# A change to a kernel

A Trainium2 kernel in raw Bass. Each change is traced through the code before it is run; then its result is given, and at the end why.

## The inputs

From the reference program:

~~~python
D_MODEL = 1024
BATCH = 1
SEQ = 128
DEPTH = 1
DEC_BATCH = 1
DEC_SEQ = 1024
PAST_LEN = 128
GRID_W = 64
GLA_HEADS = 4
GLA_KEY = D_MODEL // 2
GLA_VAL = D_MODEL
GLA_DK = GLA_KEY // GLA_HEADS
GLA_DV = GLA_VAL // GLA_HEADS
GATE_RANK = 16
GLA_TAU = 16.0
GLA_CHUNK = 64
S5_WIDTH = D_MODEL
S5_GROUP = 16
S5_GROUPS = S5_WIDTH // S5_GROUP
S5_STATE = 64
S5_CHUNK = 128
LRU_WIDTH = 3 * D_MODEL // 2
LRU_BLOCK = 128
LRU_BLOCKS = LRU_WIDTH // LRU_BLOCK
LRU_CONV = 4
LRU_C = 8.0
MLP_HIDDEN = 4 * D_MODEL
ALPHA = (2.0 * DEPTH) ** 0.25
BETA = (8.0 * DEPTH) ** -0.25
IN_WIDTHS = (GLA_KEY, GLA_KEY, GLA_VAL, GLA_VAL, 2 * GATE_RANK, S5_WIDTH, LRU_WIDTH, LRU_WIDTH, 3 * D_MODEL)
IN_COLS = sum(IN_WIDTHS)
kernel_name = "hybrid_gla_s5_rglru_flow_step"
F32 = jnp.float32
~~~

The reference program's inputs, by name, type and shape:

~~~text
x_prompt: float32 [1, 128, 1024]
x_sample: float32 [1, 1024, 1024]
state_gla: float32 [1, 1, 2, 4, 128, 256]
state_s5_re: float32 [1, 1, 2, 64, 64]
state_s5_im: float32 [1, 1, 2, 64, 64]
state_lru: float32 [1, 1, 2, 1536]
c: float32 [1, 1024]
c_ctx: float32 [1024]
w_ada: float32 [1, 1024, 6144]
b_ada: float32 [1, 6144]
w_in: float32 [1, 1024, 10272]
gla_w_gate: float32 [1, 2, 16, 512]
gla_b_gate: float32 [1, 2, 512]
gla_norm_g: float32 [1, 1024]
s5_lam_re: float32 [1, 2, 64, 64]
s5_lam_im: float32 [1, 2, 64, 64]
s5_log_step: float32 [1, 2, 64]
s5_b_re: float32 [1, 64, 64, 16]
s5_b_im: float32 [1, 64, 64, 16]
s5_c_re: float32 [1, 64, 16, 64]
s5_c_im: float32 [1, 64, 16, 64]
s5_d: float32 [1, 1024]
s5_w_glu: float32 [1, 1024, 1024]
lru_conv_w: float32 [1, 4, 1536]
lru_conv_b: float32 [1, 1536]
lru_w_a: float32 [1, 2, 12, 128, 128]
lru_b_a: float32 [1, 2, 1536]
lru_w_i: float32 [1, 2, 12, 128, 128]
lru_b_i: float32 [1, 2, 1536]
lru_lam: float32 [1, 2, 1536]
w_br_gla: float32 [1, 1024, 1024]
w_br_s5: float32 [1, 1024, 1024]
w_br_lru: float32 [1, 1536, 1024]
w_out: float32 [1, 1024, 1024]
ln1_g: float32 [1, 1024]
ln1_b: float32 [1, 1024]
ln2_g: float32 [1, 1024]
ln2_b: float32 [1, 1024]
w_mlp_in: float32 [1, 1024, 4096]
w_mlp_out: float32 [1, 4096, 1024]
~~~

## The kernel

This version passes the check below. Parts that the changes do not touch are left out, as marked.

~~~python
from contextlib import ExitStack
import numpy as np
import concourse.bass as bass
from concourse import mybir
F32 = mybir.dt.float32
F32R = mybir.dt.float32r
I32 = mybir.dt.int32
ALU = mybir.AluOpType
ACT = mybir.ActivationFunctionType
P = 128
D = 1024
KD = D // P
# ... lines 13 to 15 left out
NB = 3
BW = T // NB
# ... lines 18 to 21 left out
HEADS = 4
# ... lines 23 to 26 left out
GCH = 64
NPAIR = T // P
# ... lines 29 to 53 left out
    def __init__(self, eng, sem, i=0, per=0):
        self.eng, self.sem, self.base, self.per, self.n = eng, sem, i * per, per, 0
# ... lines 56 to 73 left out
class Core:
    def __init__(self, nc, ctx, dram):
        self.nc, self.ctx, self.dram = nc, ctx, dram
# ... lines 77 to 80 left out
    def sem(self, name):
        self.sems.append(self.nc.alloc_semaphore(name=f"stage{self.stage}_{name}"))
        return self.sems[-1]
# ... lines 84 to 87 left out
class Stream:
    def __init__(self, core, ctx, name, raw_width=UW):
# ... lines 90 to 94 left out
        self.lo = [ctx.enter_context(nc.sbuf_tensor(f"{name}_lo{s}", [P, UW], F32R)) for s in range(2)]
# ... lines 96 to 105 left out
    def load(self, sync, u, par, src, width=UW):
        sync.wait_ge(self.split_done, u + 1)
        sync.dma_start(self.raw[par][:, 0:width], src).then_inc(self.raw_in[par], 16)
# ... lines 109 to 146 left out
def modulate_and_lru(core, hhi, hlo, mod):
    nc, dram = core.nc, core.dram
    with ExitStack() as ctx:
# ... lines 150 to 152 left out
        def sem(name):
            return core.sem(name)
        NSR, NSC = 4, 5
# ... lines 156 to 188 left out
        at = [sb(f"at{d}", [P, T]) for d in range(2)]
# ... lines 190 to 208 left out
        NLATE = 6 * KD - NMOD1
        LATE_BANK = (3, 4, 7)
        with nc.Block() as block:
# ... lines 212 to 240 left out
                def store_y(i):
                    sync.wait_ge(y_done, i + 1)
                    sync.dma_start(dram["y_lru"][i + 1], y[:]).then_inc(y_out, 16)
# ... lines 244 to 313 left out
                def band(u, b, out, a=NLATE):
                    cols = slice(b * BW, (b + 1) * BW)
                    if a < NLATE:
                        part = late(a)
                    if b == 0:
                        pe.wait_ge(S.split_done, u + 3)
                    for k in range(KD):
                        w = slice(k * P, (k + 1) * P)
                        for n, (wts, r) in enumerate(((S.hi, hhi), (S.hi, hlo), (S.lo, hhi))):
                            mm = pe.matmul(out, wts[u % 2][:, w], r[:, k, cols],
                                           start=(k == 0 and n == 0), stop=(k == KD - 1 and n == 2))
                        if a < NLATE:
                            ins = pe.matmul(part[k][0], part[k][1], part[k][2], start=(k == 0), stop=(k == KD - 1))
                    if a < NLATE:
                        ins.then_inc(ada_used, 1)
                    return mm
# ... lines 330 to 487 left out
            def _(dve):
# ... lines 489 to 553 left out
                def modulation():
# ... lines 555 to 574 left out
                    for n in range(NB * KD + 1):
                        if n < NB * KD:
# ... lines 577 to 581 left out
                            for c, x0, x1 in parts:
                                ins = dve.tensor_scalar(h[n % 4][:, x0 - lo:x1 - lo], x[:, k, x0:x1], mod[:, KD + k, c:c + 1],
# ... lines 584 to 615 left out
def gla(core, hhi, hlo):
    nc, dram = core.nc, core.dram
    with ExitStack() as ctx:
# ... lines 619 to 621 left out
        def sem(name):
            return core.sem(name)
# ... lines 624 to 632 left out
        vt = sb("vt", [P, NPAIR, DV])
# ... lines 634 to 640 left out
        ident = sb("ident", [P, P])
        ones = sb("ones", [P, P])
        run = sb("run", [P, T], mybir.dt.bfloat16)
        kep = [sb(f"kep{s}", [P, BW]) for s in range(2)]
        osum = sb("osum", [P, BW])
        osq = [sb(f"osq{s}", [P, 2, BW]) for s in range(2)]
        scale = sb("gla_scale", [P, BW])
# ... lines 648 to 716 stand in the diff
            d, n = STEPS[s]
            if c == 0 and n == 0:
                return None
            if c == 0 and STEPS[s - 1][1] == 0:
                return cached[d]
            return state[(2 * s + c) % 6]
        def end_state(s, c):
            d, n = STEPS[s]
# ... lines 725 to 735 left out
        with nc.Block() as block:
            @block.sync
            def _(sync):
                sync.sem_inc(S.split_done, 2)
                def load(u):
                    S.load(sync, u, u % 2, dram["gla_units"][u])
                def load_cached(h):
                    if h:
                        sync.wait_ge(o_mm, NSTEP * (h - 1) + NPAIR + 2)
                    for d in range(2):
                        sync.dma_start(cached[d][:], dram["state_gla"][HEADS * d + h]).then_inc(state_in, 16)
# ... lines 747 to 755 stand in the diff
                load(1)
                sync.dma_start(keep[:], dram["keep"]).then_inc(small_in, 16)
                sync.dma_start(ident[:], dram["ident"]).then_inc(small_in, 16)
                load_cached(0)
# ... lines 760 to 782 stand in the diff
            def _(pool):
                pool.memset(ones[:], 1.0 / DV).then_inc(const_done, 1)
                pool.memset(eps[:], 1e-5).then_inc(const_done, 1)
                for d in range(2):
                    for s in range(2):
                        pool.memset(probs[d][s][:], 0.0).then_inc(const_done, 1)
                for u in range(len(UNITS)):
                    S.split_lo(pool, u, u % 2)
            @block.tensor
            def _(pe):
                def band(n):
                    u, b = divmod(n, NB)
                    if b == 0:
                        pe.wait_ge(S.split_done, u + 3)
                    if n >= 2:
                        pe.wait_ge(band_free, n - 1)
                    out = core.bank[n % 2][:, 0:BW]
                    cols = slice(b * BW, (b + 1) * BW)
                    for kk in range(KD):
                        w = slice(kk * P, (kk + 1) * P)
                        for x, (wts, r) in enumerate(((S.hi, hhi), (S.hi, hlo), (S.lo, hhi))):
                            mm = pe.matmul(out, wts[u % 2][:, w], r[:, kk, cols],
                                           start=(kk == 0 and x == 0), stop=(kk == KD - 1 and x == 2))
                    mm.then_inc(band_mm, 1)
                def item(key):
                    kind, h, d, x = key
                    n = ITEM[key]
                    if n >= 2:
                        on_dve, count = FREED[n - 2]
                        pe.wait_ge(free_dve if on_dve else free_act, count)
                    out = core.bank[6 + n % 2]
                    cols = slice(x * BW, (x + 1) * BW)
                    if kind == "gate":
                        mm = pe.matmul(out[:, 0:BW], wgate[32 * d:32 * d + RANK, h, :], glr[32 * d:32 * d + RANK, cols],
# ... lines 817 to 836 stand in the diff
                    d, n = STEPS[s]
                    cols = slice(n * P, (n + 1) * P)
                    if g >= 2:
                        pe.wait_ge(st_done, g - 1)
# ... lines 841 to 849 stand in the diff
                        if end_state(s, c) is None:
                            continue
                        half = c if d == 0 else 1 - c
                        rows = slice(GCH * half, GCH * half + GCH)
                        mm = pe.matmul(update_psum(s, c), kt[d][rows, n, :], vt[rows, n, :], start=True, stop=True)
                    mm.then_inc(sc_mm, 1)
                def outputs(h, s):
                    g = NSTEP * h + s
# ... lines 858 to 862 left out
                    for w in range(2):
                        out = out_psum(s)[:, w * P:(w + 1) * P]
                        vc = slice(w * P, (w + 1) * P)
                        mm = pe.matmul(out, vt[:, n, vc], probs[d][s % 2][:], start=True, stop=not inter)
                        for c in inter:
                            half = c if d == 0 else 1 - c
                            t0 = n * P + half * GCH
                            mm = pe.matmul(out[:, half * GCH:(half + 1) * GCH], start_state(s, c)[:, vc],
                                           qd[d][:, t0:t0 + GCH], start=False, stop=(c == inter[-1]))
                    mm.then_inc(o_mm, 1)
                pe.wait_ge(const_done, 6)
                for n in range(NB):
                    band(n)
                pe.wait_ge(band_free, NB)
                pe.wait_ge(small_in, 64)
                for key in PRE_GATES:
                    item(key)
                for n in range(NB, 4 * NB):
# ... lines 881 to 909 stand in the diff
                def unit_hi(u):
                    if u < len(UNITS):
# ... lines 912 to 914 left out
                def evac_band(n):
                    u, b = divmod(n, NB)
                    kind, h, w = UNITS[u]
                    cols = slice(b * BW, (b + 1) * BW)
                    src = core.bank[n % 2][:, 0:BW]
                    act.wait_ge(band_mm, n + 1)
                    if kind == "glr":
# ... lines 922 to 936 stand in the diff
                            act.wait_ge(rm_done, m - 1)
                        ins = act.activation(rr[m % 2][:], src, ACT.Silu)
                    ins.then_inc(band_free, 1)
                    if b == NB - 1:
                        unit_hi(u + 2)
                def evac_item(key):
                    kind, h, d, x = key
# ... lines 944 to 947 left out
                    if kind == "gate":
                        if h and x == 0:
                            act.wait_ge(o_mm, NSTEP * (h - 1) + NPAIR * (d + 1))
                        ins = act.activation(qd[d][:, x * BW:(x + 1) * BW], src[:, 0:BW], ACT.Identity,
                                             bias=params[:, h, d:d + 1])
                    elif kind == "key":
# ... lines 954 to 956 left out
                        ins = act.activation(kt[d][:, NB * y:NB * y + NB, :],
                                             src[:, 0:BW].rearrange("p (n m) -> p n m", n=NB), ACT.Copy)
                    elif kind == "var":
                        if NB * h + x:
                            act.wait_ge(gm_done, NB * h + x)
                        st(act.activation(scale[:], src[:, 0:BW], ACT.Ln, bias=eps[:, 0:1]))
                        act.sem_inc(free_act, 1)
# ... lines 964 to 973 stand in the diff
                    act.wait_ge(free_act, FREED[ITEM["gate", h, d, NB - 1]][1])
                    st(act.activation(ki[d][:], qd[d][:], ACT.Abs))
                    st(act.activation(ki[d][:], ki[d][:], ACT.Exp, scale=-1.0))
                    act.activation(ki[d][:], ki[d][:], ACT.Ln, bias=1.0).then_inc(ln_done, 1)
                def decays(h, d):
                    act.wait_ge(cum_done, 2 * h + d + 1)
                    st(act.activation(qd[d][:], ki[d][:], ACT.Exp, scale=1.0 / GLA_TAU))
                    act.activation(ki[d][:], ki[d][:], ACT.Exp, scale=-1.0 / GLA_TAU).then_inc(ec_done, 1)
                def square(h, b):
                    act.wait_ge(sub_done, NB * h + b + 1)
# ... lines 984 to 990 stand in the diff
                act.wait_ge(small_in, 64)
                for n in range(NB):
                    evac_band(n)
                for key in PRE_GATES:
                    evac_item(key)
                log_gates(0, 0)
                for n in range(NB, 3 * NB):
                    evac_band(n)
                decays(0, 0)
                for n in range(3 * NB, 4 * NB):
# ... lines 1001 to 1035 stand in the diff
                def forget(h, d):
                    dve.wait_ge(ln_done, 2 * h + d + 1)
                    st(dve.scalar_tensor_tensor(qd[d][:], qd[d][:], 0.0, ki[d][:], ALU.min, ALU.subtract))
                def accumulate(h, d):
                    a, c = qd[d][:], ki[d][:]
                    if d:
                        a, c = rev(a), rev(c)
                    dve.tensor_tensor_scan(c, run[:], a, 0.0, ALU.mult, ALU.add).then_inc(cum_done, 1)
                def keys(h, d):
                    dve.wait_ge(band_free, NB * UNITS.index(("k", h, 0)) + NB)
                    dve.wait_ge(ec_done, 2 * h + d + 1)
# ... lines 1047 to 1052 stand in the diff
                        g, y = divmod(m - 2, NB)
# ... lines 1054 to 1060 stand in the diff
                def queries(h, d):
                    dve.tensor_tensor(qd[d][:], q[:], qd[d][:], ALU.mult).then_inc(gated, 1)
# ... lines 1063 to 1070 stand in the diff
                        dve.tensor_copy(ov, psum).then_inc(o_done, 1)
                    else:
                        dve.tensor_tensor(ov, ov, psum, ALU.add).then_inc(o_done, 1)
                def advance(h, s):
                    g = NSTEP * h + s
                    d, n = STEPS[s]
# ... lines 1077 to 1082 left out
                    for c in range(2):
# ... lines 1084 to 1090 left out
                        if src is None:
# ... lines 1092 to 1094 left out
                                                        update_psum(s, c), ALU.mult, ALU.add))
                    st.sync()
                    dve.sem_inc(st_done, 1)
# ... lines 1098 to 1107 stand in the diff
                    ov = band_of(h, b)
                    dve.tensor_tensor(osum[:], ov[:, 0], ov[:, 1], ALU.add).then_inc(os_done, 1)
                def centre(h, b):
                    key = ("mean", h, 0, b)
                    dve.wait_ge(item_mm, ITEM[key] + 1)
                    mean = item_bank(key)[:, 0:BW].unsqueeze(1).to_broadcast([P, 2, BW])
                    ins = dve.tensor_tensor(band_of(h, b), band_of(h, b), mean, ALU.subtract)
                    ins.then_inc(free_dve, 1)
                    dve.wait_ge(free_dve, FREED[ITEM[key]][1])
# ... lines 1117 to 1140 stand in the diff
                dve.wait_ge(const_done, 6)
                forget(0, 0)
                accumulate(0, 0)
                keys(0, 0)
                ended(0, 0, 0)
                ended(0, 0, 1)
                queries(0, 0)
                ended(0, 0, 2)
                for h in range(HEADS):
                    for s in range(NSTEP):
                        advance(h, s)
                        if s:
# ... lines 1153 to 1209 stand in the diff
KW = SCH * S5I
def s5_and_gates(core, hhi, hlo):
    nc, dram = core.nc, core.dram
    with ExitStack() as ctx:
# ... lines 1214 to 1216 left out
        def sem(name):
            return core.sem(name)
        H1, H2 = slice(0, S5P), slice(S5P, P)
        UNITS_U, UNITS_G = KD, 3 * KD
        UNITS = UNITS_U + UNITS_G
        BANDS_U = NB * UNITS_U
        LEAD = 12
        LAST = NBT
# ... lines 1225 to 1235 left out
        ident = sb("s5_ident", [P, P])
        gate = [sb(f"gate{s}", [P, T]) for s in range(2)]
        up = [g[:].rearrange("p (s c) -> p s c", s=SCH) for g in gate]
        with ExitStack() as early:
# ... lines 1240 to 1248 left out
            sq = tmp_sb("phsq", [P, 2, GROUPS])
# ... lines 1250 to 1285 left out
        tab_in, y_out = [tab_in0, tab_in1], [y_out0, y_out1]
# ... lines 1287 to 1461 left out
                def band(n):
                    u, b = divmod(n, NB)
                    par = u % 2
                    if b == 0:
                        pe.wait_ge(S.split_done, u + 3)
                    if n >= 2:
                        pe.wait_ge(band_free, n - 1)
                    out = core.bank[n % 2][:, 0:BW]
                    cols = slice(b * BW, (b + 1) * BW)
                    for k in range(KD):
                        w = slice(k * P, (k + 1) * P)
                        for x, (wts, r) in enumerate(((S.hi, hhi), (S.hi, hlo), (S.lo, hhi))):
                            mm = pe.matmul(out, wts[par][:, w], r[:, k, cols],
                                           start=(k == 0 and x == 0), stop=(k == KD - 1 and x == 2))
                    mm.then_inc(band_done, 1)
                def item(k):
                    if k >= 2:
                        pe.wait_ge(item_free, k - 1)
                    return core.bank[2 + k % 2]
# ... lines 1481 to 1885 left out
def merge(core, mod, x1, xsum):
    nc, dram = core.nc, core.dram
    with ExitStack() as ctx:
# ... lines 1889 to 1891 left out
        def sem(name):
            return core.sem(name)
        USED0 = 9
        GLU, LRU, GLA_, S5_, OUT = range(5)
        ORDER = [list(range(8)), [8, 9, 10, 11, 0, 1, 2, 3, 4, 5, 6, 7], [8, 9, 10, 11, 0, 1, 2, 3],
# ... lines 1897 to 1911 left out
        y_out = [sem(f"y_out{s}") for s in range(2)]
# ... lines 1913 to 1929 left out
        def fill_act(act, n, src=None, slot=None, f=None):
# ... lines 1931 to 1944 left out
        def fill_dve(dve, n, src=None, slot=None, f=None):
# ... lines 1946 to 2150 left out
def layer_norm(core, x, xsum, gain, bias, name, store=None):
    nc, dram = core.nc, core.dram
# ... lines 2153 to 2156 left out
        def sem(n):
            return core.sem(f"{name}_{n}")
        ones = sb("ones", [P, P])
        eps = sb("eps", [P, 1])
        g, be = sb("g", [P, KD]), sb("b", [P, KD])
        sq = [sb(f"sq{b}", [P, KD, BW]) for b in range(NB)]
        qs = [sb(f"qs{b}", [P, BW]) for b in range(NB)]
        sd = [sb(f"sd{b}", [P, BW]) for b in range(NB)]
        const_done, g_in, mean_mm, cent_done, sq_done, qs_done, var_mm, sd_done, norm_done, dve_s, out_done, y_out = (
            sem(n) for n in ("const_done", "g_in", "mean_mm", "cent_done", "sq_done", "qs_done", "var_mm", "sd_done", "norm_done", "dve_s",
                             "out_done", "y_out"))
# ... lines 2168 to 2224 left out
    nc, dram = core.nc, core.dram
# ... lines 2226 to 2229 left out
        def sem(name):
            return core.sem(name)
# ... lines 2232 to 2239 left out
        sq = sb("mlp_sq", [P, BW])
# ... lines 2241 to 2367 left out
def build(nc, dram):
    with ExitStack() as ctx:
        core = Core(nc, ctx, dram)
        mod = ctx.enter_context(nc.sbuf_tensor("mod", [P, 6 * KD, 2], F32))
# ... lines 2372 to 2377 left out
        x1 = ctx.enter_context(nc.sbuf_tensor("x1", [P, KD, T], F32))
# ... lines 2379 to 2398 left out
def layout(a):
    f = {n: np.asarray(v) for n, v in a.items()}
    cols = np.cumsum((0, 512, 512, 1024, 1024, 32, 1024, 1536, 1536, 3072))
# ... lines 2402 to 2421 left out
    pad = np.zeros((D, P), np.float32)
    pad[:, 0:RANK], pad[:, 32:32 + RANK] = glr[:, 0:RANK], glr[:, RANK:]
    uq, uk, uv, ur = (units(m, slice(None)) for m in (q, k, v, r))
# ... lines 2425 to 2434 stand in the diff
    out["gla_wgate"] = wgate
    prm = np.concatenate([f["gla_b_gate"][0].reshape(2, HEADS, P),
                          f["gla_norm_g"][0].reshape(HEADS, 2, P).transpose(1, 0, 2)], axis=0)
    out["gla_params"] = np.ascontiguousarray(prm.transpose(2, 1, 0))
    out["s5_units"] = np.concatenate([units(u, slice(None)), ug])
    out["s5_lam"] = np.ascontiguousarray(np.stack([f["s5_lam_re"][0], f["s5_lam_im"][0]]).transpose(0, 1, 3, 2)).reshape(2, P, GROUPS)
# ... lines 2441 to 2449 left out
    order = [LBLK - HG + k for k in range(HG)] + list(range(LBLK - HG))
# ... lines 2451 to 2469 left out
def kernel(**inputs):
# ... lines 2471 to 2473 left out
    arrays, dram = {}, {}
    for name, a in layout(inputs).items():
        arrays[f"in_{name}"] = a
        dram[name] = nc.dram_tensor(f"in_{name}", a.shape, mybir.dt.from_np(a.dtype), kind="ExternalInput").ap()
    for name, shape in SCRATCH.items():
        dram[name] = nc.dram_tensor(f"mid_{name}", shape, F32, kind="Internal").ap()
    for name, shape in OUTPUTS.items():
        dram[name] = nc.dram_tensor(f"out_{name}", shape, F32, kind="ExternalOutput").ap()
    build(nc, dram)
    got = run_bass_kernel_spmd(nc, [arrays], core_ids=[0]).results[0]
# ... lines 2484 to 2488 left out
~~~

## The check

Each version is built for the chip and then run in the instruction-level simulator with its race detector on. The run must end, and the outputs must be finite and agree with the reference within bounds. A version can fail by a data race, a semaphore race, a deadlock, NaN or inf, wrong values, a read of memory that it has not written, or a refusal by the build. The simulator fills memory that was never written with NaN and refuses most reads of bytes that still belong to an earlier tile. The race detector takes semaphore waits and drains, with what follows from them, as order. Queue order serves between TensorE's matmuls and transposes, except in the row-tile case below; on another engine it does not order a compute instruction's write after an earlier compute instruction's read, whatever the distance. It also counts as data races, when nothing orders them, two engines on one PSUM bank and 32-partition quadrant, reads included; two matmuls from different row tiles of one tiling mode into one bank and quadrant; and two Pool instructions in which different Q7 cores both read or both write the same 16 partitions, the cores being counted from each operand's start partition. A wait on an engine's compute instruction covers its earlier compute instructions. Most reads of SBUF or PSUM bytes last written under another tensor's name are refused, padding included.

## Change 1, to the kernel above

~~~diff
--- before.py
+++ after.py
@@ -648,69 +648,90 @@
         eps = sb("gla_eps", [P, 1])
         rr = [sb(f"rr{s}", [P, BW]) for s in range(2)]
         (small_in, state_in, band_mm, band_free, item_mm, free_act, free_dve, act_s, dve_s, ln_done, cum_done, ec_done, ke_done,
-         gated, sc_mm, st_done, o_mm, o_done, os_done, sub_done, sq_done, vs_done, rs_done, gm_done, rm_done, y_done, y_out, final_done,
+         k_free, gated, sc_mm, st_done, o_mm, o_done, os_done, sub_done, sq_done, vs_done, rs_done, gm_done, rm_done, final_done,
          const_done) = (
             sem(n) for n in (
                 "small_in", "state_in", "band_mm", "band_free", "item_mm", "free_act", "free_dve", "act_s", "dve_s", "ln_done",
-                "cum_done", "ec_done", "ke_done", "gated", "sc_mm", "st_done", "o_mm", "o_done", "os_done", "sub_done",
-                "sq_done", "vs_done", "rs_done", "gm_done", "rm_done", "y_done", "y_out", "final_done", "const_done"))
+                "cum_done", "ec_done", "ke_done", "k_free", "gated", "sc_mm", "st_done", "o_mm", "o_done", "os_done", "sub_done",
+                "sq_done", "vs_done", "rs_done", "gm_done", "rm_done", "final_done", "const_done"))
+        y_out = [sem(f"y_out{b}") for b in range(NB)]
         final_out = [sem(f"final_out{d}") for d in range(2)]
         NSTEP = 2 * NPAIR
         STEPS = [(0, n) for n in range(NPAIR)] + [(1, 0)] + [(1, n) for n in range(NPAIR - 1, 0, -1)]
         PIECES = ((0, 1, 2), (0, 2, 1))
-        NVT = (NPAIR + 1) // 2
+        LAST = HEADS - 1
+        VALUES = [[(0, 1), (2, 3), (4, 5), (6, 7), (8,)]] + [[(0,)] + [(n,) for n in range(NPAIR - 1, 0, -1)]] * LAST
+        FREED_AT = {n: s for s, (d, n) in enumerate(STEPS) if d}
+        SILU = [(w, b) for w in range(2) for b in range(NB)]
+        SILU_LAST = [(w, b) for b in (2, 1, 0) for w in range(2)]
         UNITS = [("glr", 0, 0), ("q", 0, 0), ("k", 0, 0), ("v", 0, 0), ("v", 0, 1)]
-        HEAD_BANDS = []
+        HEAD_UNIT = []
         for h in range(HEADS):
-            first = NB * len(UNITS)
-            if h + 1 < HEADS:
-                UNITS += [("v", h + 1, 0), ("v", h + 1, 1), ("q", h + 1, 0), ("k", h + 1, 0)]
+            HEAD_UNIT.append(len(UNITS))
+            if h < LAST:
+                UNITS += [("v", h + 1, 0), ("v", h + 1, 1), ("k", h + 1, 0), ("q", h + 1, 0)]
+            else:
+                UNITS += [("r", LAST, 0), ("r", LAST, 1)]
             if h:
                 UNITS += [("r", h - 1, 0), ("r", h - 1, 1)]
-            HEAD_BANDS.append(range(first, NB * len(UNITS)))
-        TAIL_BANDS = range(NB * len(UNITS), NB * len(UNITS) + 2 * NB)
-        UNITS += [("r", HEADS - 1, 0), ("r", HEADS - 1, 1)]
+        def norm_band(h, i):
+            return i if h < LAST else NB - 1 - i
         def step_band(h, s):
-            at = s if h else (s if s < 12 else None)
-            if h + 1 == HEADS:
-                at = s - 12 if s >= 12 else None
-            return [] if at is None else [HEAD_BANDS[h][at]]
+            first = NB * HEAD_UNIT[h]
+            if h == LAST:
+                return [first + s] if s < 6 else [first + s - 2] if 8 <= s < 14 else []
+            return [first + s] if h or s < 12 else []
         def step_items(h, s):
             got = []
             if s == 0:
-                got.append(("gate", h, 1, 2))
-            if h and 1 <= s <= NB:
-                got.append(("mean", h - 1, 0, s - 1))
-            if h and 4 <= s < 4 + NB:
-                got.append(("var", h - 1, 0, s - 4))
+                if h:
+                    got.append(("value", h, 0, NPAIR - 1))
+                got.append(("gate", h, 1, 0))
+            if s == 1:
+                got += [("gate", h, 1, 1), ("gate", h, 1, 2)]
             if 7 <= s < 7 + NB:
                 got.append(("key", h, 1, s - 7))
-            if h + 1 < HEADS:
+            if h < LAST:
+                if s == 0 and h:
+                    got.append(("key", h, 0, 2))
                 if s == 9:
                     got += [("gate", h + 1, 0, 0), ("gate", h + 1, 0, 1)]
                 if s == 10:
                     got.append(("gate", h + 1, 0, 2))
-                if s >= 15:
-                    got.append(("key", h + 1, 0, s - 15))
+                if s >= 10:
+                    got.append(("value", h + 1, 0, s - 10))
+                if s >= 16:
+                    got.append(("key", h + 1, 0, s - 16))
+            else:
+                if s == 0:
+                    got.append(("key", h, 0, 2))
+                if s in (13, 16):
+                    got.append(("mean", h, 0, (s - 13) // 3))
+                if s == 15:
+                    got.append(("var", h, 0, 0))
+            if h and 8 <= s < 8 + NB:
+                got.append(("var", h - 1, 0, s - 8))
+            if h and 6 <= s < 6 + NB:
+                got.append(("mean", h - 1, 0, s - 6))
             return got
-        def turn_items(h):
-            return [("value", h, 0, x) for x in range(NVT)] + [("gate", h, 1, 0), ("gate", h, 1, 1)]
         PRE_GATES = [("gate", 0, 0, b) for b in range(NB)]
         PRE_KEYS = [("key", 0, 0, x) for x in range(NB)]
-        TAIL_MEANS = [("mean", HEADS - 1, 0, b) for b in range(NB)]
-        TAIL_VARS = [("var", HEADS - 1, 0, b) for b in range(NB)]
+        PRE_VALUES = [("value", 0, 0, x) for x in range(len(VALUES[0]))]
+        TAIL = [("var", LAST, 0, 1), ("mean", LAST, 0, 2), ("var", LAST, 0, 2)]
         ITEM, FREED = {}, []
-        order = PRE_GATES + PRE_KEYS
+        order = PRE_GATES + PRE_KEYS + PRE_VALUES
         for h in range(HEADS):
-            order = order + turn_items(h)
             for s in range(NSTEP):
                 order = order + step_items(h, s)
         counts = [0, 0]
-        for key in order + TAIL_MEANS + TAIL_VARS:
+        for key in order + TAIL:
             on_dve = key[0] == "mean"
             ITEM[key] = len(FREED)
             counts[on_dve] += 1
             FREED.append((on_dve, counts[on_dve]))
+        def last_value(h, s):
+            n = STEPS[s][1]
+            return next(("value", h, 0, x) for x, group in enumerate(VALUES[h]) if n in group)
         def item_bank(key):
             return core.bank[6 + ITEM[key] % 2]
         def start_state(s, c):
@@ -747,9 +768,11 @@
                 def store_final(h, d):
                     sync.wait_ge(final_done, 2 * h + d + 1)
                     sync.dma_start(dram["new_gla"][HEADS * d + h], final[d][:]).then_inc(final_out[d], 16)
-                def store_y(h):
-                    sync.wait_ge(y_done, h + 1)
-                    sync.dma_start(dram["y_gla"][2 * h + 2:2 * h + 4].rearrange("a p n -> p a n"), o[h % 2][:]).then_inc(y_out, 16)
+                def store_y(h, j):
+                    w, b = (SILU if h < LAST else SILU_LAST)[j]
+                    cols = slice(b * BW, (b + 1) * BW)
+                    sync.wait_ge(rm_done, 2 * NB * h + j + 1)
+                    sync.dma_start(dram["y_gla"][2 * h + 2 + w][:, cols], o[h % 2][:, w, cols]).then_inc(y_out[b], 16)
                 load(0)
                 sync.dma_start(wgate[0:64], dram["gla_wgate"]).then_inc(small_in, 16)
                 sync.dma_start(params[:], dram["gla_params"]).then_inc(small_in, 16)
@@ -760,23 +783,31 @@
                 for u in range(2, 7):
                     load(u)
                 for h in range(HEADS):
-                    first = HEAD_BANDS[h][0] // NB
+                    first = HEAD_UNIT[h]
+                    store_final(h, 0)
                     load(first + 2)
+                    if h >= 2:
+                        store_y(h - 2, 2 * NB - 1)
                     load(first + 3)
-                    store_final(h, 0)
-                    if h >= 2:
-                        store_y(h - 2)
-                    if h + 1 < HEADS:
+                    if h < LAST:
                         load(first + 4)
                         load(first + 5)
-                    store_final(h, 1)
-                    if h + 1 < HEADS:
+                        store_final(h, 1)
                         load_cached(h + 1)
-                    for u in range(first + 6, HEAD_BANDS[h][-1] // NB + 3):
-                        load(u)
-                store_y(HEADS - 2)
-                store_y(HEADS - 1)
-                sync.wait_ge(y_out, 16 * HEADS)
+                        if h:
+                            load(first + 6)
+                            load(first + 7)
+                            for j in range(2 * NB - 1):
+                                store_y(h - 1, j)
+                    else:
+                        for j in range(2 * NB):
+                            if j == 2:
+                                store_final(h, 1)
+                            store_y(h - 1, j)
+                for j in range(2 * NB):
+                    store_y(LAST, j)
+                for b in range(NB):
+                    sync.wait_ge(y_out[b], 32 * HEADS)
                 for d in range(2):
                     sync.wait_ge(final_out[d], 16 * HEADS)
             @block.gpsimd
@@ -817,20 +848,22 @@
                                        start=True, stop=True)
                     elif kind == "key":
                         pe.wait_ge(ke_done, NB * (2 * h + d) + x + 1)
+                        kp = kep[(NB * (2 * h + d) + x) % 2]
                         for y in range(NB):
-                            mm = pe.transpose(out[:, y * P:(y + 1) * P], kep[x % 2][:, y * P:(y + 1) * P], ident[:])
+                            mm = pe.transpose(out[:, y * P:(y + 1) * P], kp[:, y * P:(y + 1) * P], ident[:])
                     elif kind == "value":
-                        for y in range(min(2, NPAIR - 2 * x)):
-                            n0 = (2 * x + y) * P
+                        group = VALUES[h][x]
+                        pe.wait_ge(band_free, NB * UNITS.index(("v", h, 1)) + group[-1] // NB + 1)
+                        for y, n0 in enumerate(group):
                             for w in range(2):
                                 c0 = y * DV + w * P
-                                mm = pe.transpose(out[:, c0:c0 + P], v[:, w, n0:n0 + P], ident[:])
+                                mm = pe.transpose(out[:, c0:c0 + P], v[:, w, n0 * P:(n0 + 1) * P], ident[:])
                     elif kind == "mean":
                         pe.wait_ge(os_done, NB * h + x + 1)
                         mm = pe.matmul(out[:, 0:BW], ones[:], osum[:], start=True, stop=True)
                     else:
                         pe.wait_ge(vs_done, NB * h + x + 1)
-                        mm = pe.matmul(out[:, 0:BW], ones[:], osq[x % 2][:, 0, :], start=True, stop=True)
+                        mm = pe.matmul(out[:, 0:BW], ones[:], osq[(NB * h + x) % 2][:, 0, :], start=True, stop=True)
                     mm.then_inc(item_mm, 1)
                 def scores(h, s):
                     g = NSTEP * h + s
@@ -841,9 +874,11 @@
                         pe.wait_ge(o_done, g - 1)
                     if n == 0:
                         pe.wait_ge(gated, 2 * h + d + 1)
-                    if s == 0:
-                        pe.wait_ge(free_act, FREED[ITEM["value", h, 0, NVT - 1]][1])
-                    if s >= NPAIR and (n == 0 or n % 3 == 2):
+                    if d == 0:
+                        pe.wait_ge(free_act, FREED[ITEM[last_value(h, s)]][1])
+                        if n % 3 == 0:
+                            pe.wait_ge(free_act, FREED[ITEM["key", h, 0, PIECES[0].index(n // 3)]][1])
+                    elif n == 0 or n % 3 == 2:
                         pe.wait_ge(free_act, FREED[ITEM["key", h, 1, PIECES[1].index(n // 3)]][1])
                     pe.matmul(scores_psum(s), ki[d][:, cols], qd[d][:, cols], start=True, stop=True)
                     for c in range(2):
@@ -881,29 +916,22 @@
                     band(n)
                 for key in PRE_KEYS:
                     item(key)
-                for n in range(4 * NB, 5 * NB):
-                    band(n)
+                band(4 * NB)
+                band(4 * NB + 1)
+                item(PRE_VALUES[0])
+                band(4 * NB + 2)
+                for key in PRE_VALUES[1:]:
+                    item(key)
                 for h in range(HEADS):
-                    pe.wait_ge(band_free, 5 * NB if h == 0 else HEAD_BANDS[h - 1][2 * NB])
-                    for key in turn_items(h):
-                        item(key)
-                    scores(h, 0)
                     for s in range(NSTEP):
-                        if s + 1 < NSTEP:
-                            scores(h, s + 1)
+                        scores(h, s)
                         for n in step_band(h, s):
                             band(n)
                         for key in step_items(h, s):
                             item(key)
                         outputs(h, s)
-                for x in range(NB):
-                    band(TAIL_BANDS[x])
-                    item(TAIL_MEANS[x])
-                band(TAIL_BANDS[NB])
-                for x in range(NB):
-                    item(TAIL_VARS[x])
-                for x in (4, 5):
-                    band(TAIL_BANDS[x])
+                for key in TAIL:
+                    item(key)
             @block.scalar
             def _(act):
                 st = Chain(act, act_s)
@@ -922,15 +950,18 @@
                         ins = act.activation(glr[:, cols], src, ACT.Copy)
                     elif kind in "qk":
                         if h:
-                            act.wait_ge(gated, 2 * h)
+                            act.wait_ge(gated if kind == "q" else k_free, 2 * h)
                         if kind == "q":
                             ins = act.activation(q[:, cols], src, ACT.Copy, scale=DK ** -0.5)
                         else:
                             ins = act.activation(k[:, cols], src, ACT.Copy)
                     elif kind == "v":
                         if h:
-                            act.wait_ge(item_mm, ITEM["value", h - 1, 0, NVT - 1] + 1)
+                            act.wait_ge(item_mm, ITEM["value", h - 1, 0, len(VALUES[h - 1]) - 1] + 1)
                         ins = act.activation(v[:, w, cols], src, ACT.Copy)
+                    elif h == LAST:
+                        act.wait_ge(item_mm, ITEM["value", h, 0, NPAIR - 1] + 1)
+                        ins = act.activation(v[:, w, cols], src, ACT.Silu)
                     else:
                         m = 2 * NB * h + NB * w + b
                         if m >= 2:
@@ -964,10 +995,11 @@
                         act.activation(scale[:], scale[:], ACT.Exp, scale=-0.5).then_inc(rs_done, 1)
                         return
                     else:
-                        if h and x == 0:
-                            act.wait_ge(o_mm, NSTEP * h)
-                        n = min(2, NPAIR - 2 * x)
-                        ins = act.activation(vt[:, 2 * x:2 * x + n, :],
+                        group = VALUES[h][x]
+                        n0, n = group[0], len(group)
+                        if h:
+                            act.wait_ge(o_mm, NSTEP * (h - 1) + FREED_AT[n0] + 1)
+                        ins = act.activation(vt[:, n0:n0 + n, :],
                                              src[:, 0:n * DV].rearrange("p (n m) -> p n m", n=n), ACT.Copy)
                     ins.then_inc(free_act, 1)
                 def log_gates(h, d):
@@ -984,7 +1016,8 @@
                     if NB * h + b >= 2:
                         hb, bb = divmod(NB * h + b - 2, NB)
                         act.wait_ge(item_mm, ITEM["var", hb, 0, bb] + 1)
-                    act.activation(osq[b % 2][:], o[h % 2][:, :, b * BW:(b + 1) * BW], ACT.Square).then_inc(sq_done, 1)
+                    y = norm_band(h, b)
+                    act.activation(osq[(NB * h + b) % 2][:], o[h % 2][:, :, y * BW:(y + 1) * BW], ACT.Square).then_inc(sq_done, 1)
                 unit_hi(0)
                 unit_hi(1)
                 act.wait_ge(const_done, 6)
@@ -1001,35 +1034,34 @@
                     evac_band(n)
                 for key in PRE_KEYS:
                     evac_item(key)
-                for n in range(4 * NB, 5 * NB):
-                    evac_band(n)
+                evac_band(4 * NB)
+                evac_band(4 * NB + 1)
+                evac_item(PRE_VALUES[0])
+                evac_band(4 * NB + 2)
+                for key in PRE_VALUES[1:]:
+                    evac_item(key)
                 for h in range(HEADS):
-                    for key in turn_items(h):
-                        evac_item(key)
                     for s in range(NSTEP):
                         for n in step_band(h, s):
                             evac_band(n)
                         for key in step_items(h, s):
                             evac_item(key)
-                        if s == 0:
+                        if s == 1:
                             log_gates(h, 1)
-                        if h and 2 <= s < 2 + NB:
-                            square(h - 1, s - 2)
                         if s == 4:
                             decays(h, 1)
-                        if h + 1 < HEADS:
+                        if h and 7 <= s < 7 + NB:
+                            square(h - 1, s - 7)
+                        if h < LAST:
                             if s == 10:
                                 log_gates(h + 1, 0)
                             if s == 13:
                                 decays(h + 1, 0)
-                for x in range(2):
-                    evac_band(TAIL_BANDS[x])
-                    square(HEADS - 1, x)
-                square(HEADS - 1, 2)
-                for x in range(NB):
-                    evac_item(TAIL_VARS[x])
-                for x in range(2, 2 * NB):
-                    evac_band(TAIL_BANDS[x])
+                        elif s in (14, 17):
+                            square(h, (s - 14) // 3)
+                evac_item(TAIL[0])
+                square(LAST, 2)
+                evac_item(TAIL[2])
             @block.vector
             def _(dve):
                 st = Chain(dve, dve_s)
@@ -1047,6 +1079,7 @@
                     last = slice(GCH - 1, T, GCH) if d == 0 else slice(0, T, GCH)
                     st.mark(dve.tensor_copy(dec[d][:], qd[d][:, last]))
                     st(dve.tensor_tensor(ki[d][:], k[:], ki[d][:], ALU.mult))
+                    dve.sem_inc(k_free, 1)
                 def ended(h, d, x):
                     m = NB * (2 * h + d) + x
                     if m >= 2:
@@ -1054,7 +1087,7 @@
                         dve.wait_ge(item_mm, ITEM["key", g // 2, g % 2, y] + 1)
                     y = PIECES[d][x]
                     n = BW // GCH
-                    dve.tensor_tensor(kep[x % 2][:].rearrange("p (c t) -> p c t", t=GCH),
+                    dve.tensor_tensor(kep[m % 2][:].rearrange("p (c t) -> p c t", t=GCH),
                                       ki[d][:, y * BW:(y + 1) * BW].rearrange("p (c t) -> p c t", t=GCH),
                                       dec[d][:, y * n:(y + 1) * n].unsqueeze(2).to_broadcast([P, n, GCH]),
                                       ALU.mult).then_inc(ke_done, 1)
@@ -1063,8 +1096,8 @@
                 def collect(h, s):
                     d, n = STEPS[s]
                     dve.wait_ge(o_mm, NSTEP * h + s + 1)
-                    if s == 0 and h >= 2:
-                        dve.wait_ge(y_out, 16 * (h - 1))
+                    if d == 0 and n % NB == 0 and h >= 2:
+                        dve.wait_ge(y_out[n // NB], 32 * (h - 1))
                     ov = o[h % 2][:, :, n * P:(n + 1) * P]
                     psum = out_psum(s).rearrange("p (v t) -> p v t", v=2)
                     if d == 0:
@@ -1098,10 +1131,13 @@
                     if n == 0:
                         dve.sem_inc(final_done, 1)
                 def band_of(h, b):
-                    return o[h % 2][:, :, b * BW:(b + 1) * BW]
+                    y = norm_band(h, b)
+                    return o[h % 2][:, :, y * BW:(y + 1) * BW]
                 def total(h, b):
-                    if b == 0:
+                    if h < LAST:
                         dve.wait_ge(o_done, NSTEP * (h + 1))
+                    else:
+                        dve.wait_ge(o_done, NSTEP * h + FREED_AT[max(NB * norm_band(h, b), 1)] + 1)
                     if h or b:
                         hb, bb = divmod(NB * h + b - 1, NB)
                         dve.wait_ge(item_mm, ITEM["mean", hb, 0, bb] + 1)
@@ -1117,24 +1153,22 @@
                     dve.sem_inc(sub_done, 1)
                 def spread(h, b):
                     dve.wait_ge(sq_done, NB * h + b + 1)
-                    sq = osq[b % 2]
+                    sq = osq[(NB * h + b) % 2]
                     dve.tensor_tensor(sq[:, 0], sq[:, 0], sq[:, 1], ALU.add).then_inc(vs_done, 1)
                 def normalise(h, b):
                     dve.wait_ge(rs_done, NB * h + b + 1)
                     for w in range(2):
-                        ov = o[h % 2][:, w, b * BW:(b + 1) * BW]
+                        ov = band_of(h, b)[:, w]
                         st.mark(dve.scalar_tensor_tensor(ov, ov, params[:, h, 2 + w:3 + w], scale[:], ALU.mult, ALU.mult))
                     st.sync()
                     dve.sem_inc(gm_done, 1)
-                def resonate(h, x):
-                    w, b = divmod(x, NB)
-                    m = 2 * NB * h + x
+                def resonate(h, j):
+                    w, b = (SILU if h < LAST else SILU_LAST)[j]
+                    cols = slice(b * BW, (b + 1) * BW)
+                    gain = v[:, w, cols] if h == LAST else rr[(2 * NB * h + j) % 2][:]
                     dve.wait_ge(band_free, NB * UNITS.index(("r", h, w)) + b + 1)
-                    ov = o[h % 2][:, w, b * BW:(b + 1) * BW]
-                    dve.tensor_tensor(ov, ov, rr[m % 2][:], ALU.mult).then_inc(rm_done, 1)
-                    if x == 2 * NB - 1:
-                        dve.wait_ge(rm_done, m + 1)
-                        dve.sem_inc(y_done, 1)
+                    ov = o[h % 2][:, w, cols]
+                    dve.tensor_tensor(ov, ov, gain, ALU.mult).then_inc(rm_done, 1)
                 st(dve.memset(run[:], 1.0))
                 st(dve.memset(run[:, ::GCH], 0.0))
                 dve.wait_ge(small_in, 64)
@@ -1153,57 +1187,68 @@
                             collect(h, s - 1)
                         elif h:
                             collect(h - 1, NSTEP - 1)
+                        if h and 8 <= s < 8 + NB:
+                            spread(h - 1, s - 8)
+                        if h and 7 <= s < 7 + NB:
+                            centre(h - 1, s - 7)
+                        if h and 6 <= s < 6 + NB:
+                            total(h - 1, s - 6)
+                        if s == 3:
+                            forget(h, 1)
+                        if s == 4:
+                            accumulate(h, 1)
+                        if s == 6:
+                            keys(h, 1)
+                            ended(h, 1, 0)
+                        if s == 7:
+                            ended(h, 1, 1)
+                            queries(h, 1)
+                        if s == 8:
+                            ended(h, 1, 2)
+                        if h and 9 <= s < 9 + NB:
+                            normalise(h - 1, s - 9)
                         if h >= 2 and s == 0:
                             resonate(h - 2, 2 * NB - 1)
-                        if h and s <= NB:
-                            if s:
-                                centre(h - 1, s - 1)
-                            if s < NB:
-                                total(h - 1, s)
-                        if s == 5:
-                            keys(h, 1)
-                            queries(h, 1)
-                        if h and NB <= s < 2 * NB:
-                            spread(h - 1, s - NB)
-                        if h and 4 <= s < 4 + NB:
-                            normalise(h - 1, s - 4)
-                        if s == 2:
-                            forget(h, 1)
-                        if s == 3:
-                            accumulate(h, 1)
-                        if s == 6:
-                            ended(h, 1, 0)
-                            ended(h, 1, 1)
-                        if s == 7:
-                            ended(h, 1, 2)
-                        if h + 1 < HEADS:
-                            if s == 11:
+                        if h and h < LAST and s >= 13:
+                            resonate(h - 1, s - 13)
+                        if h == LAST and 9 <= s < 9 + 2 * NB:
+                            resonate(h - 1, s - 9)
+                        if h < LAST:
+                            if s == 12:
                                 forget(h + 1, 0)
-                            if s == 12:
+                            if s == 13:
                                 accumulate(h + 1, 0)
-                            if s == 14:
+                            if s == 15:
                                 keys(h + 1, 0)
                                 ended(h + 1, 0, 0)
+                            if s == 16:
                                 ended(h + 1, 0, 1)
+                                queries(h + 1, 0)
+                            if s == 17:
+                                ended(h + 1, 0, 2)
+                        else:
+                            if s in (13, 16):
+                                total(h, (s - 13) // 3)
+                            if s in (14, 17):
+                                centre(h, (s - 14) // 3)
                             if s == 15:
-                                queries(h + 1, 0)
+                                spread(h, 0)
                             if s == 16:
-                                ended(h + 1, 0, 2)
-                        if h and s > 12:
-                            resonate(h - 1, s - 13)
-                collect(HEADS - 1, NSTEP - 1)
-                resonate(HEADS - 2, 2 * NB - 1)
-                m = HEADS - 1
-                for b in range(NB):
-                    total(m, b)
-                    centre(m, b)
-                    if b:
-                        spread(m, b - 1)
-                spread(m, NB - 1)
-                for b in range(NB):
-                    normalise(m, b)
-                for x in range(2 * NB):
-                    resonate(m, x)
+                                normalise(h, 0)
+                            if s == 17:
+                                resonate(h, 0)
+                                resonate(h, 1)
+                collect(LAST, NSTEP - 1)
+                total(LAST, 2)
+                spread(LAST, 1)
+                centre(LAST, 2)
+                normalise(LAST, 1)
+                spread(LAST, 2)
+                resonate(LAST, 2)
+                resonate(LAST, 3)
+                normalise(LAST, 2)
+                resonate(LAST, 4)
+                resonate(LAST, 5)
 G4 = 4
 NBT = GROUPS // G4
 LAGS = SCH + 1
@@ -2425,10 +2470,12 @@
     seq = [units(pad, slice(None))[0], uq[0], uk[0], uv[0], uv[1]]
     for h in range(HEADS):
         if h + 1 < HEADS:
-            seq += [uv[2 * h + 2], uv[2 * h + 3], uq[h + 1], uk[h + 1]]
+            seq += [uv[2 * h + 2], uv[2 * h + 3], uk[h + 1], uq[h + 1]]
+        else:
+            seq += [ur[2 * h], ur[2 * h + 1]]
         if h:
             seq += [ur[2 * h - 2], ur[2 * h - 1]]
-    out["gla_units"] = np.stack(seq + [ur[2 * HEADS - 2], ur[2 * HEADS - 1]])
+    out["gla_units"] = np.stack(seq)
     wgate = np.zeros((64, HEADS, DK), np.float32)
     for e in range(2):
         wgate[32 * e:32 * e + RANK] = f["gla_w_gate"][0, e].reshape(RANK, HEADS, DK)
~~~

### Trace

1. Hunks in order.
   - Setup: semaphores `y_done`/`y_out` become `k_free` and `y_out[0..2]`; new `VALUES`, `FREED_AT`, `SILU_LAST`; unit order v, v, k, q; item lists on banks 6/7.
   - Sync: `store_y` per (w, band), loads and `store_final` reordered.
   - PE: `kep`/`osq` parity, per-group value waits, score waits, no score lookahead, short tail.
   - ACT: k waits `k_free`, the last head's Silu goes into `v`, `vt` evacuates per block, steps moved.
   - DVE: `k_free`, y_out waits, `norm_band`, `resonate`, new order.
   - Layout: `gla_units` order.

2. Sizes. Nine 128-column blocks fit 3 bands of 384 (PIECES, 3 transposes per key), so NPAIR=9 and NSTEP=18. STEPS: s=0..8 is d=0, s=9 is n=0, s=10..17 is n=8..1. FREED_AT: 0→9, 8→10, 1→17.

3. Units. UNITS is 5, then 4, 6, 6, 4: HEAD_UNIT = 5, 9, 15, 21, total 25. `seq` gives the same order: v, v, k, q, then r; the last head has ur[6], ur[7], ur[4], ur[5]. Loads: 0..6, then 7..10, 11..16, 17..22, 23..24. Each unit is loaded once.

4. Can value transposes read `v` too early? The old bulk wait is gone. Head 0, x=0: `band_free` ≥ 12+0+1=13, band 12 being v w=1 b=0. Group (2,3) waits 14, (8,) waits 15. Later heads have v bands at s=0..5 and values from s=10. Every w=0 band is evacuated earlier by ACT, so the one count covers both halves.

5. `vt` overwrite. Head h+1's x=0 (n=0) evacuates at s=10 after o_mm 18h+10, which is outputs(h,9), the last reader of block 0. x=8 (n=1) is at the next s=0 and waits 18(h+1), outputs(h,17). PE has issued both by then. `scores` waits on `last_value`: n=0 uses x=0, n=1 uses x=8. No block is read stale.

6. Does ACT deadlock at s=0? evac_band(v, h+1) waits `item_mm` for value(h,8), which PE issues in step 0 after that band. The value item waits on FREED[n-2], value 7 from s=17 (with key(h,0,1) between), and on `band_free` for a v band evacuated in the previous head, so PE reaches it. Then gate(h,1,0) needs the key evacuated at s=17, and key(h,0,2) needs value 8's evacuation, which ACT does next. It moves forward. In the last head the Silu into `v` uses the same count, when all nine blocks have been transposed; an `item_mm` wait covers PE's earlier transposes.

7. k and q swapped. `keys` waits on k's band only, and `queries` has no band wait. In head 0 there is no r unit either. Is q for queries(1,0) at s=16 ordered? q bands are evacuated at s=9..11; ACT issues decays(1,0) at s=13; DVE's keys(1,0) at s=15 waits `ec_done` ≥ 3. A wait on an engine's compute instruction covers its earlier compute instructions, so q is ordered. Overwriting: k at s=6 waits `k_free` 2(h+1), supplied by keys(h,1) in DVE s=6, whose ec_done comes from ACT s=4. q at s=9 waits `gated`, supplied at DVE s=7.

8. Key d=1: ended at DVE 6, 7, 8; PE items at 7, 8, 9; scores need x=0 at s=9, x=1 at s=10, x=2 at s=13. Key d=0 of the next head: ended 15, 16, 17; items 16, 17, next 0. `kep` parity now follows m, and m-2's item is waited for; PE uses the same formula.

9. Norm pipeline, middle head. total(h-1,b) at DVE 6+b, mean at PE 6+b, centre at 7+b, square at ACT 7+b, spread at DVE 8+b, var at PE 8+b, normalise at 9+b. At s=8 PE order is key, var 0, mean 2. Spread 0 needs ACT s=7; centre 1 needs mean 1 of s=7; then total 2 releases mean 2. At s=9 gate 0 needs the bank of mean 2, freed by centre(h-1,2) in DVE s=9, which needs scores(9) and outputs(8), both already issued. ACT's var 1 waits gm_done from normalise 0, which needs rs_done of s=8. No cycle.

10. Removed lookahead. collect at d=1 adds onto the d=0 copy in `o` with no direct wait. The tightest case is n=8, s=8 then s=10: scores(10) waits `o_done` g-1, covering collect(8), and outputs(10) follow. collect(10)'s `o_mm` wait carries that order. `probs` at s needs outputs(s-2), which DVE waited for in collect at s-1.

11. resonate and `rr`. Heads 0 and 1: r bands s=12..17, resonate s=13..17 plus the next s=0. Head 2: bands s=8..13, resonate 9..14, each after normalise of its band. evac m waits rm_done m-1, i.e. resonate m-2. At DVE s=13 resonate 0 needs only ACT s=12 before `accumulate` releases ACT's decays.

12. Stores. Each band gets two stores per head, 32 increments. collect in head h waits 32(h-1), all stores of heads up to h-2. Head h-1's stores need its resonates, issued after these collects, so no other increment can meet the wait. Store j=5 of head h-2 is released by DVE s=0, before collect(h,6) at s=7. The end waits for 128 = 4·2·16. Waiting the full total suits the Trainium skill's DMA page, which says only the full count means that all data landed.

13. Sync order. store_final(h,0) now precedes load(first+2). The printed `if n == 0` increments final_done at step 0, and ACT needs that unit at s=2. load_cached needs outputs(h,10), while unit first+6 is wanted by ACT at s=14. Stores j=0..4 come after both next-head loads. No cycle. The final_out wait on DVE is in left-out lines.

14. Last head. norm_band reverses: b=0 is blocks 6..8, o_done 54+12+1, reached by collect(12) at DVE s=13; b=1 needs s=15, reached at 16; b=2 needs s=17. mean 13/16, square 14/17, spread 15, normalise 16, resonate 17. Tail: spread 1 → PE var 1; total 2 → mean 2; centre 2 → ACT square 2; normalise 1 then spread 2 → var 2, whose evacuation waits gm_done 11. SILU_LAST puts band 2 at j=0,1, band 1 at 2,3, band 0 at 4,5, matching the normalised bands. centre's write follows total's read through os_done and mean's item_mm.

15. Operands. `v` slices and `rr` are both 384 wide and in SBUF; a one-block value fills 256 columns of a 512-column bank. The net gain is two semaphores; the total is in left-out lines. Evacuation lines 944-947 and 954-956 are unseen.

16. Weighing. No fault appears in the printed lines. The riskiest new access is DVE's read of q in queries(1,0), closed by `dve.wait_ge(ec_done, 2 * h + d + 1)` in keys(1,0). The forecast is that the version passes.

Verdict before the run: it passes the check (chance of passing: 86 in 100).

### Result

The version passed the check. It also gave the right result on a Trainium2 chip.

## Why change 1 passed

A near version deadlocked:

~~~text
DeadlockException: Deadlock detected!
simulate(): machine quiescent with 17 timeline(s) still parked — deadlock:
  core 0 I-4869: parked on SemWait { wait: SyncWait { sync_type: semaphore, id: 133, ant_name: Some("stage2_final_done"), wait_mode: sem_ge_imm, wait_value: Some(4), wait_reg: None }, receive_overhead_ns: 0 }
  core 0 I-4994: parked on SemWait { wait: SyncWait { sync_type: semaphore, id: 102, ant_name: Some("stage2_gla_hi_done"), wait_mode: sem_ge_imm, wait_value: Some(15), wait_reg: None }, receive_overhead_ns: 35 }
[cut]
~~~

From that version to this one:

~~~diff
--- before.py
+++ after.py
@@ -690,6 +690,4 @@
             if s == 1:
                 got += [("gate", h, 1, 1), ("gate", h, 1, 2)]
-            if h and 6 <= s < 6 + NB:
-                got.append(("mean", h - 1, 0, s - 6))
             if 7 <= s < 7 + NB:
                 got.append(("key", h, 1, s - 7))
@@ -714,4 +712,6 @@
             if h and 8 <= s < 8 + NB:
                 got.append(("var", h - 1, 0, s - 8))
+            if h and 6 <= s < 6 + NB:
+                got.append(("mean", h - 1, 0, s - 6))
             return got
         PRE_GATES = [("gate", 0, 0, b) for b in range(NB)]
~~~

The tightest place is the item order at s=8 of heads 1 to 3. Two PSUM banks alternate, so `pe.wait_ge(free_dve if on_dve else free_act, count)` makes each item wait until item n-2 is freed.

In the passing version, s=7 gives key 0, mean 1 and s=8 gives key 1, var 0, mean 2. Var 0 therefore reuses mean 1's bank. `centre(h - 1, s - 7)` frees that bank within DVE's step 8. Mean 2 reuses key 1's bank, which ACT frees.

The near version has the mean lines ahead of the key lines. Step 7 is then mean 1, key 0 and step 8 is mean 2, key 1, var 0. Var 0 needs mean 2's bank, which only centre 2 frees, in DVE's step 9. Before that, DVE runs `advance(h, s)`, which reads what scores(h, 9) write, and `collect(h, s - 1)`, which waits for outputs(h, 8). PE issues both only after step 8's items, so the cycle closes.

The message does not name this pair. It shows a wait on `stage2_final_done` for 4, which fits `store_final(1, 1)`. That increment comes from step 9 of head 1, so a stop at head 1's step 8 is the likely place.

The deciding rule comes from the code: a bank must not wait on a release that lies behind the same step's outputs.

The trace in hindsight. The forecast was right. Step 9 decided it: it wrote out "PE order is key, var 0, mean 2", placed centre 1 in DVE's step 8 and checked the bank handed from mean 2 to gate 0 at s=9. It did not state the bank dependence of var 0 on mean 1, which the near version breaks, and step 16 named the q read as riskiest instead. Steps 13 and 15 left points to unprinted lines: the `final_out` wait, the semaphore total and parts of the evacuations. The pass settles these for this program in the simulator, and the chip run gave the right result.

To carry over. When items that alternate between two PSUM banks are reordered within a step, list for each item the one two places earlier and check that its release can run before this step's outputs, not behind a wait on them.
